# A change to a kernel

A Trainium2 kernel in raw Bass. Each change is traced through the code before it is run; then its result is given, and at the end why.

## The inputs

From the reference program:

~~~python
D_MODEL = 1024
BATCH = 1
SEQ = 256
DEPTH = 1
HEAD_DIM = 64
ROPE_DIM = HEAD_DIM // 4
ROPE_THETA = 500000.0
Q_BLOCK = 128
EPS = 1e-6
NEG_INF = -1e30
FORCED_SCORE = 1e6
NSA_HEADS = 8
NSA_KV_HEADS = 2
NSA_GROUP = NSA_HEADS // NSA_KV_HEADS
CMP_LEN = 32
CMP_STRIDE = 16
CMP_HIDDEN = 128
SLC_BLOCK = 64
SLC_TOPN = 8
WINDOW = 512
DSA_HEADS = 8
KV_LORA = 128
NOPE_DIM = HEAD_DIM - ROPE_DIM
IDX_HEADS = 8
IDX_DIM = 64
IDX_TOPK_MAX = 256
D_FF = ((8 * D_MODEL + 3 * 256 - 1) // (3 * 256)) * 256
IN_SPLITS = (NSA_HEADS * HEAD_DIM,) + (NSA_KV_HEADS * HEAD_DIM,) * 6 + (
    3 * NSA_HEADS, DSA_HEADS * HEAD_DIM, KV_LORA, ROPE_DIM, IDX_HEADS * IDX_DIM, IDX_DIM, IDX_HEADS)
IN_WIDTH = sum(IN_SPLITS)
GRID_W = 64
CTX_LEN = 256
CHUNK = 64
GLA_HEADS = 4
GLA_DK = 64
GLA_DV = 128
GLA_GATE_RANK = 16
GLA_GATE_TAU = 16.0
RET_HEADS = 4
RET_DK = 128
RET_DV = 128
RET_GAMMA_EXP0 = 5
ROPE_BASE = 10000.0
N_EXPERTS = 16
EC_CAPACITY_FACTOR = 2
EXPERT_FF = 1408
N_ADA = 6
def setup_inputs(seed=0):
    out = dict(first_inputs(seed))
    for name, value in second_inputs(seed + 1).items():
        if name != "x":
            out[name + "_2"] = value
    return out
def setup_inputs(seed=0):
    import zlib
    import numpy as np
    out = dict(_drawn_inputs(seed))
    spreads = {}
    factors = {'g_post_mix': 2.863,
     'g_post_ffn': 3.322,
     'cmp_pe': 2.953,
     'cmp_b1': 8.0,
     'cmp_b2': 8.0,
     'g_kv_norm': 3.778,
     'norm1_w_2': 5.189,
     'gla_gate_b_2': 5.672,
     'gla_norm_w_2': 8.0,
     'ret_norm_w_2': 8.0,
     'norm2_w_2': 5.898}
    for name, (base, spread) in spreads.items():
        noise = np.random.default_rng([zlib.crc32(name.encode()), seed]).standard_normal(out[name].shape)
        drawn = base * np.exp(spread * noise) if base else spread * noise
        out[name] = jnp.asarray(drawn.astype(out[name].dtype))
    for name, factor in factors.items():
        out[name] = (out[name] * factor).astype(out[name].dtype)
    return out
~~~

## The kernel

This version passes the check below. Parts that the changes do not touch are left out, as marked.

~~~python
import math
import numpy as np
import concourse.bass as bass
from concourse import mybir
from contextlib import ExitStack
F32 = mybir.dt.float32
U32 = mybir.dt.uint32
R32 = mybir.dt.float32r
ALU = mybir.AluOpType
ACT = mybir.ActivationFunctionType
AX = mybir.AxisListType
# ... lines 12 to 21 stand in the diff
Z_COLS = (1024, 1056)
# ... lines 23 to 27 left out
    for g, (_, w) in enumerate(groups):
# ... lines 29 to 32 left out
DENSE = {"in1": (G_IN1, 8), "out1": (G_OUT, 8), "gu": (G_GU, 8), "dn": (G_OUT, 22), "in2": (G_IN2, 8), "out2": (G_OUT, 8)}
PLAN = {k: dense_plan(*v) for k, v in DENSE.items()}
PLAN_CTX = dense_plan(G_CTX, 8)
def weave(done, counts, needs, main, turns):
    out = []
    while any(done[k] < counts[k] for k in main):
        for k in turns:
            if done[k] < counts[k] and all(done[a] >= n for a, n in needs.get((k, done[k]), ())):
                out.append(k)
                done[k] += 1
    return out
def schedules():
    n = {"p": 3, "f": 40, "0": 18, "1": 18, "i": 24, "d": 7, "c": 14}
    done = dict.fromkeys(n, 0)
    att = weave(done, n, {}, "p", "fp")
    needs = {}
# ... lines 49 to 54 left out
    att += "f" * (n["f"] - done["f"])
    n = {"u": 8, "n": 5}
# ... lines 57 to 67 stand in the diff
def const_table():
# ... lines 69 to 99 left out
    al, bl = a % 64, b % 64
# ... lines 101 to 110 left out
    tt = np.stack([p, p + 128], axis=1)
# ... lines 112 to 117 left out
        at, parts = 0, []
# ... lines 119 to 130 left out
PO = {}
_at = 0
for _n, _w in PCOLS:
    PO[_n] = (_at, _w)
# ... lines 135 to 149 left out
    def sig(self, name, *index):
        engine, lane, *event = name.split()
        key = f"{engine}_{lane}"
        if key not in self.sems:
            self.sems[key] = self.make(f"s_{key}")
        n = self.count[key] = self.count.get(key, 0) + 1
        if event:
            if self.dry:
                assert (name, *index) not in self.value, (name, index)
                self.value[(name, *index)] = n
            assert self.value[(name, *index)] == n, (name, index)
        self.latest[engine] = (self.sems[key], n)
        return self.sems[key], 1
    def at(self, name, *index):
        if self.dry:
            return None, 0
        engine, lane, _ = name.split()
        return self.sems[f"{engine}_{lane}"], self.value[(name, *index)]
# ... lines 168 to 172 left out
    def wait_ge(self, s, v):
        if s is not None and self.met.get(id(s), 0) < v:
            self.met[id(s)] = v
            self.e.wait_ge(s, v)
class Dry:
    def then_inc(self, s, n):
        return self
    def wait_ge(self, s, v):
        pass
# ... lines 182 to 189 left out
def build(nc, D, out, coff):
    ctx = ExitStack()
    with ctx:
# ... lines 193 to 197 left out
        sig, at, prev = book.sig, book.at, book.prev
        ncst = D["consts"].shape[1]
        CT = sb("CT", ncst)
        PT = sb("PT", NPAR)
# ... lines 202 to 207 left out
        ring = sb("ring", NRING)
        arena = sb("arena", ARENA)
        PS = ctx.enter_context(nc.psum_tensor("PS", [128, 8, 512], F32))
        PSF = PS[:, :, :].rearrange("p b n -> p (b n)")
        Xv = X[:, :].rearrange("p (t d) -> p t d", t=2)
        top = [0]
        places = {}
        def al(n):
            o = top[0]
            top[0] += n
            assert top[0] <= ARENA, (top[0], ARENA)
            v = arena[:, o:o + n]
            places[id(v)] = (v, arenaR[:, o:o + n])
            return v
        def rnd(v):
            return places[id(v)][1]
        def two(v):
            return v.rearrange("p (t d) -> p t d", t=2)
        mods2, mc2, affs2, lg = al(2048), al(64), al(48), al(8)
# ... lines 227 to 232 left out
        top[0] = at_start
        pr = al(2 * 2544)
# ... lines 235 to 237 left out
        top[0] = top_pr
        QT, DQT, IQT = al(1024), al(1024), al(1024)
# ... lines 240 to 251 left out
        top[0] = at_start
        Y1, s21, st2 = al(2048), al(8), al(4)
        Y1v = two(Y1)
        top[0] = top_pr
        HH2, gq = al(2048), al(1024)
        SG, SR = arena[:, ARENA - 2048:ARENA - 1024], arena[:, ARENA - 1024:ARENA]
        top[0] = base
        GU, th = al(22 * 256), al(512)
# ... lines 260 to 266 left out
        top[0] = base_c
        Y2, s22, GUH = al(2048), al(8), al(5632)
        Y2v = two(Y2)
        top[0] = bottom2
        hT2 = al(2048)
# ... lines 272 to 274 left out
        junk3, st3 = al(2048), al(4)
        top[0] = base2
        pj = al(2 * 3616)
        pjv = two(pj)
        pjg = al(1024)
        GW2, GBr2 = pjg[:, 0:512], pjg[:, 512:1024]
        OG, OR = pjv[:, :, 512:1024], pjv[:, :, 1568:2080]
# ... lines 282 to 295 stand in the diff
        top[0] = base2
        junkf, st4, YE, AF, s4, AT, m8, MK, RKN = al(2048), al(4), al(4096), al(32), al(8), al(256), al(8), al(32), al(32)
# ... lines 298 to 301 left out
        def C(name, lo=0, hi=None):
            late, o, w = coff[name]
            return (CT2 if late else CT)[:, o + lo:o + (w if hi is None else hi)]
        def PR(name, lo=0, hi=None):
            o, w = PO[name]
# ... lines 307 to 312 stand in the diff
        sinA = C("sinA").rearrange("p (t c) -> p t c", t=2).unsqueeze(2)
        once = {k: sem(f"s_{k}") for k in ("c1", "x", "consts", "par", "ga1m", "ga1f", "ga2m", "ga2f", "b2v", "x2", "gqm", "gqf",
                                           "ctx", "gw", "rlog", "gateb", "consts2", "gw2", "gateb2", "gnorm", "fin", "out")}
        def loaded(name):
            return once[name], 16
# ... lines 318 to 321 left out
        SRC, ORDER = {}, []
# ... lines 323 to 325 left out
        def want_ada(n):
            u = n % 24
            want("ada", n, (D["w_ada"] if n < 24 else D["w_ada_2"])[u], SLOT)
        def want_dense(S, i):
            g, k0, kk = PLAN[S][i]
            n = kk * DENSE[S][0][g][1]
            want(S, i, D["w_" + S][i][:, 0:n], n)
        n_ada = 0
        for n_ada in range(8):
# ... lines 335 to 338 left out
        n_ada = 8
# ... lines 340 to 353 left out
        for k in FFN:
# ... lines 355 to 360 left out
                want("ctx", i, D["w_ctx"][i][:, 0:n], n)
# ... lines 362 to 374 stand in the diff
        for grp in range(4):
# ... lines 376 to 383 left out
                HIGH[S, i] = len(HIGH)
        high_before = {}
        for (S, i), j in HIGH.items():
            high_before[S, i] = next((k for k, v in HIGH.items() if v == j - NHIGH), None)
        PLACE, BEFORE, uses, holder = {}, {}, [0] * (NRAW + NHIGH), [None] * (NRAW + NHIGH)
# ... lines 389 to 395 stand in the diff
            BEFORE[k] = [holder[x] for x in range(s, s + m) if holder[x] is not None]
            for x in range(s, s + m):
                holder[x] = k
        def slot(name, i):
            s, n = PLACE[name, i]
            w = SRC[name, i][1]
            return Slot(ring[:, s * SLOT:s * SLOT + w], ringR[:, s * SLOT:s * SLOT + w], (s_ring[s], 16 * n))
        def high(S, i):
            o = (NRAW + HIGH[S, i] % NHIGH) * SLOT
# ... lines 405 to 410 stand in the diff
                return at("pe cmp mm", i)
# ... lines 412 to 416 left out
        def out_ready(S, g, t):
            last = max(i for i, x in enumerate(PLAN[S]) if x[0] == g)
# ... lines 419 to 424 stand in the diff
            cact, parts = (cact1, ada_parts) if n < 24 else (cact2, ada_parts) if n < 32 else (cact3, ada_parts3)
            return cact.rearrange("p (k m) -> p k m", k=8), parts[:, 256 * (n % 2):256 * (n % 2) + 256]
# ... lines 427 to 433 left out
        def tensor(e):
            w = Waits(e)
            mm = e.matmul
# ... lines 437 to 468 stand in the diff
                    b = banks[k // 2 % len(banks)]
                    w.wait_ge(*at(f"v {S} x0"))
                    w.wait_ge(*at(f"a {S} x1"))
                    for f in free(k):
                        w.wait_ge(*f)
                    for j in (k, k + 1):
                        for t in range(2):
                            i = tr(PS[:, b, 256 * (j % 2) + 128 * t:256 * (j % 2) + 128 * t + 128], two(junk)[:, t, 128 * j:128 * j + 128])
                    i.then_inc(*sig(f"pe {S} tr", k))
                    yield
            def dense(S, xh, xl, bank, free):
                groups, nk = DENSE[S]
                for n, (g, k0, kk) in enumerate(PLAN[S]):
                    wc = groups[g][1]
# ... lines 483 to 730 left out
                def free(g, t):
                    return [at("v nf h", 6), at("a nf h", 4)] if g < 2 else [at("v gu gn", g - 2, t)]
                d = dense("gu", tile(rnd(HH3)), tile(rnd(hT)), lambda g, t: 2 * (g % 2) + t, free)
# ... lines 734 to 740 left out
            def context():
# ... lines 742 to 776 left out
                L, KW = two(CX[:, 0:1024]), CX[:, 1024:2048].rearrange("p (d t n) -> p d t n", d=2, t=2)
# ... lines 778 to 821 left out
            lanes = {"g": ffn(), "c": context()}
            for k in FFN:
# ... lines 824 to 871 stand in the diff
# ... lines 872 to 884 left out
                for d in range(2):
                    for t in range(2):
                        w.wait_ge(*at("v gla ke", 7))
                        w.wait_ge(*at("a gla qs", 7))
                        if d:
                            w.wait_ge(*at("v gla pm", 0, t))
                        for h in range(4):
# ... lines 892 to 899 stand in the diff
                        for d in range(2):
                            w.wait_ge(*at("v gla pm", 1, 1))
                            i = mm(PS[:, 4 + t, 128 * h:128 * h + 128], PM[d][:, 512 * t + 128 * h:512 * t + 128 * h + 128],
                                   pjv[:, t, 512 + 128 * h:640 + 128 * h], start=first, stop=False, skip_group_check=True)
                            first = False
# ... lines 905 to 922 left out
                for k in range(4):
# ... lines 924 to 929 left out
                    if k % 2:
                        i.then_inc(*sig("pe gla ot", k // 2))
# ... lines 932 to 937 stand in the diff
                    for k in range(4):
# ... lines 939 to 946 stand in the diff
                            i.then_inc(*sig("pe ret tr", n, k // 2))
                yield
                for h in range(4):
# ... lines 950 to 958 left out
                    w.wait_ge(*at("v ret pr", h))
# ... lines 960 to 965 stand in the diff
                            mm(PS[:, b, 0:128], p[:, 256 * j + 128 * t:256 * j + 128 * t + 128], pjv[:, j, 2592 + 128 * h:2720 + 128 * h], start=j == 0, stop=j == 1)
                        mm(PS[:, b, 128:384], RQT[:, 256 * h + 128 * t:256 * h + 128 * t + 128], SR[:, 256 * h:256 * h + 256], start=True, stop=True).then_inc(*sig("pe ret o", h, t))
                    yield
                yield
                for k in range(4):
# ... lines 971 to 976 left out
# ... lines 977 to 988 stand in the diff
                pass
# ... lines 990 to 1082 left out
        def vector(e):
            w = Waits(e)
            tt, ts, cp = e.tensor_tensor, e.tensor_scalar, e.tensor_copy
            def stt(o, a, s, b, o0, o1):
                return e.scalar_tensor_tensor(out=o, in0=a, scalar=s, in1=b, op0=o0, op1=o1)
            def chain():
                w.wait_ge(*prev("v"))
            def silu(name, cols, cact, th):
                ov = cact.rearrange("p (k m) -> p k m", k=8)
                m = 32 // len(cols)
                for n, c in enumerate(cols):
                    t8 = th[:, 8 * n:8 * n + 8]
                    w.wait_ge(*at(f"a {name} th", n))
                    stt(t8, t8, 1.0, PR(c), ALU.add, ALU.mult).then_inc(*sig(f"v {name} th", n))
                    chain()
# ... lines 1098 to 1121 stand in the diff
                stt(dst[:, 0:8], mv[:, base_ + 8:base_ + 16, which], 1.0, g, ALU.add, ALU.mult)
                cp(dst[:, 8:16], mv[:, base_:base_ + 8, which]).then_inc(*sig(f"v {S} affine"))
            def norm(S, src, junk, st, banks, aff, dst):
# ... lines 1125 to 1138 left out
            def halves(S, j, hi, lo):
                chain()
                cp(hi, lo[0]).then_inc(*sig(f"v {S} xh", j))
                chain()
                tt(lo[1], lo[0], hi, ALU.subtract).then_inc(*sig(f"v {S} xl", j))
            def pieces(x, o):
                return x[:, o:o + 512], rnd(x)[:, o:o + 512]
            def low(S, n):
                if n < len(PLAN[S]):
                    s = slot(S, n)
                    w.wait_ge(*s.ready)
                    w.wait_ge(*at(f"a {S} hi", n))
                    tt(s.viewr, s.view, high(S, n), ALU.subtract).then_inc(*sig(f"v {S} lo", n))
            def group_end(S, n):
                g, k0, kk = PLAN[S][n]
                return g if k0 + kk == DENSE[S][1] else None
# ... lines 1155 to 1487 left out
            def log_sigmoid(S, dst, x, u):
                chain()
                stt(u, x, -1.0, x, ALU.mult, ALU.max).then_inc(*sig(f"v {S} abs"))
                w.wait_ge(*at(f"a {S} ln"))
                return stt(dst, x, 0.0, u, ALU.min, ALU.subtract)
# ... lines 1493 to 1575 left out
            for t in range(2):
                post("dn", t, Y2v, s22, mods[:, 1024:2048])
# ... lines 1578 to 1584 stand in the diff
            chain()
            for j in range(4):
                cp(rnd(HH4)[:, 512 * j:512 * j + 512], hT2[:, 512 * j:512 * j + 512]).then_inc(*sig("v in2 xh", j))
            w.wait_ge(*at("pe in2 z"))
            chain()
            for j in range(4):
# ... lines 1591 to 1603 stand in the diff
                w.wait_ge(*at("g ret gate", n))
                for t in range(2):
                    for h in range(4):
                        o = O[:, t, 128 * h:128 * h + 128]
# ... lines 1608 to 1633 stand in the diff
                    for t in range(2):
                        w.wait_ge(*at("a gla kn", n))
                        tt(KN[:, d, t, :], EK[n % 2][:, 0:256], pjv[:, t, 256:512], ALU.mult).then_inc(*sig("v gla kn", n))
# ... lines 1637 to 1690 left out
                cp(hT2[:, 0:512], PS[:, 0, :]).then_inc(*sig("v gla ot"))
                yield
            def retention():
# ... lines 1694 to 1704 stand in the diff
                        tt(tv[:, 0], x1, cb, ALU.mult)
# ... lines 1706 to 1739 left out
                for t in range(2):
# ... lines 1741 to 1744 left out
                    ts(sv[:, 0, t, :], sv[:, 0, t, :], 1.0 / 128, None, ALU.mult).then_inc(*sig("v ret"))
                    chain()
                    tt(o4, o4, sv[:, 0, t, :].unsqueeze(2).broadcast_to([128, 4, 128]), ALU.subtract).then_inc(*sig("v ret mean", t))
# ... lines 1748 to 1765 stand in the diff
                w.wait_ge(*out_ready("out2", 1, t))
# ... lines 1767 to 1841 left out
        def scalar(e):
# ... lines 1843 to 1846 left out
            def chain():
                w.wait_ge(*prev("a"))
# ... lines 1849 to 1860 stand in the diff
            def norm(S, src, junk, st, banks, aff, dst, free=()):
# ... lines 1862 to 1868 left out
                for k in range(0, 8, 2):
                    if k % 4 == 0:
# ... lines 1871 to 1874 left out
                        else:
                            for j in (k, k + 1):
                                i = act(dst[:, 256 * j:256 * j + 256], PS[:, b, 256 * (j % 2):256 * (j % 2) + 256], ACT.Identity,
                                        scale=aff[:, j:j + 1], bias=aff[:, 8 + j:9 + j])
                            i.then_inc(*sig(f"a {S} h", k))
                    yield
            def top_half(S, n):
                if n < len(PLAN[S]):
                    s = slot(S, n)
                    w.wait_ge(*s.ready)
                    if high_before[S, n] is not None:
                        w.wait_ge(*used(*high_before[S, n]))
                    act(high(S, n), s.view, ACT.Copy).then_inc(*sig(f"a {S} hi", n))
            def group_end(S, n):
                g, k0, kk = PLAN[S][n]
                return g if k0 + kk == DENSE[S][1] else None
# ... lines 1891 to 2061 left out
            def log_sigmoid(S, u):
                w.wait_ge(*at(f"v {S} abs"))
                act(u, u, ACT.Exp, scale=-1.0).then_inc(*sig(f"a {S} exp"))
                chain()
                act(u, u, ACT.Ln, bias=1.0).then_inc(*sig(f"a {S} ln"))
            def context():
# ... lines 2068 to 2093 left out
                KW = CX[:, 1024:2048].rearrange("p (d t n) -> p d t n", d=2, t=2)
# ... lines 2095 to 2112 left out
            lanes = {"g": ffn(), "c": context()}
# ... lines 2114 to 2127 left out
            w.wait_ge(*at("v ctx pre", 1))
# ... lines 2129 to 2149 stand in the diff
                    w.wait_ge(*ready[t])
                    for h in range(4):
                        chain()
# ... lines 2153 to 2165 stand in the diff
                for d in range(2):
# ... lines 2167 to 2187 left out
                yield
# ... lines 2189 to 2199 stand in the diff
                for h in range(4):
                    act(DM[:, 512 * h:512 * h + 512], C("Rm"), ACT.Exp, scale=lg[:, 4 + h:5 + h])
                    act(TH[:, 512 * h:512 * h + 512], C("Rp"), ACT.Exp, scale=lg[:, h:h + 1]).then_inc(*sig("a ret dm", h))
                yield
                yield
# ... lines 2205 to 2212 stand in the diff
                        w.wait_ge(*at("v ret ga"))
                        act(GAr, GAr, ACT.Exp).then_inc(*sig("a ret ga"))
                    yield
                    yield
                    yield
# ... lines 2218 to 2231 stand in the diff
            for t in range(2):
# ... lines 2233 to 2260 left out
        def gpsimd(e):
            w = Waits(e)
            def chain():
                w.wait_ge(*prev("g"))
# ... lines 2265 to 2289 left out
            for h in range(4):
                dm, t_ = DM[:, 512 * h:512 * h + 512], TH[:, 512 * h:512 * h + 512]
                w.wait_ge(*at("a ret dm", h))
                e.tensor_tensor(dm, dm, t_, ALU.mult).then_inc(*sig("g ret"))
# ... lines 2294 to 2299 stand in the diff
                    th_, gg = TH[:, 512 * (2 * n + t):512 * (2 * n + t) + 512], pjv[:, t, c0:c0 + 512]
                    w.wait_ge(*at("a ret th", n, t))
                    e.tensor_scalar(th_, th_, 0.5, 0.5, ALU.mult, ALU.add).then_inc(*sig("g ret"))
                    chain()
                    e.tensor_tensor(gg, gg, th_, ALU.mult).then_inc(*sig("g ret"))
# ... lines 2305 to 2314 stand in the diff
            w.wait_ge(*at("a nr sq", 1))
# ... lines 2316 to 2319 left out
        def sync(e):
            w = Waits(e)
            for k in ORDER:
                s, _ = PLACE[k]
# ... lines 2324 to 2354 left out
        c0, n = groups[g]
# ... lines 2356 to 2374 left out
    gate, up = I["w_gate_up"][0][:, 0:2816], I["w_gate_up"][0][:, 2816:]
    gu = [x[:, f:f + 256] for f in range(0, 2816, 256) for x in (gate, up)]
# ... lines 2377 to 2436 left out
~~~

## The check

Each version is built for the chip and then run in the instruction-level simulator with its race detector on. The run must end, and the outputs must be finite and agree with the reference within bounds. A version can fail by a data race, a semaphore race, a deadlock, NaN or inf, wrong values, a read of memory that it has not written, or a refusal by the build. The simulator fills memory that was never written with NaN and refuses most reads of bytes that still belong to an earlier tile. The race detector takes semaphore waits and drains, with what follows from them, as order. Queue order serves between TensorE's matmuls and transposes, except in the row-tile case below; on another engine it does not order a compute instruction's write after an earlier compute instruction's read, whatever the distance. It also counts as data races, when nothing orders them, two engines on one PSUM bank and 32-partition quadrant, reads included; two matmuls from different row tiles of one tiling mode into one bank and quadrant; and two Pool instructions in which different Q7 cores both read or both write the same 16 partitions, the cores being counted from each operand's start partition. A wait on an engine's compute instruction covers its earlier compute instructions. Most reads of SBUF or PSUM bytes last written under another tensor's name are refused, padding included.

## Change 1, to the kernel above

~~~diff
--- before.py
+++ after.py
@@ -12,10 +12,11 @@
 SLOT = 2048
 NRAW = 9
 NHIGH = 3
+KEPT = 4
 EPS = 1e-6
 NEG = -1e30
 G_IN1 = [(0, 512), (512, 512), (1024, 512), (1536, 512), (2048, 496)]
-G_IN2 = [(0, 512), (512, 512), (1056, 512), (1568, 512), (2080, 512), (2592, 512), (3104, 512)]
+G_IN2 = [(0, 512), (1568, 512), (2080, 512), (512, 512), (2592, 512), (3104, 512), (1056, 512)]
 G_CTX = [(256, 256), (512, 512), (2080, 512), (2592, 512)]
 G_GU = [(512 * g, 512) for g in range(11)]
 G_OUT = [(0, 512), (512, 512)]
@@ -57,11 +58,10 @@
     nf = list("un") + ["u"] * 7 + ["n"] * 4
     n = {"g": 23, "c": 22}
     ffn = weave(dict.fromkeys(n, 0), n, {}, "gc", "gc")
-    n2 = list("un") + ["u"] * 9 + ["n"] * 4
-    n = {"f": 22, "g": 17, "r": 17}
-    done = dict.fromkeys(n, 0)
-    gla = weave(done, n, {}, "gr", "fgr")
-    gla += "f" * (n["f"] - done["f"])
+    n2 = list("uuunuuuunnnn") + ["u"] * 10
+    n = {"w": 14, "g": 16, "r": 17, "t": 2}
+    needs = {("g", 1): [("w", 3)], ("g", 10): [("w", 9)], ("r", 0): [("w", 6)], ("r", 5): [("w", 11)], ("t", 0): [("w", 12)], ("t", 1): [("w", 14)]}
+    gla = weave(dict.fromkeys(n, 0), n, needs, "wgrt", "wgrt")
     return att, nf, ffn, n2, gla
 ATT, NF, FFN, N2, GLA = schedules()
 LATE = ("Mf", "Mb", "mskf", "mskb", "Rp", "Rm", "cosR", "sinR", "H4")
@@ -282,14 +282,16 @@
         after_pj = top[0]
         HH4 = al(2048)
         top[0] = after_pj
-        RQT, RKT = al(1024), al(1024)
+        top[0] = after_pj + 2048
         SGN = [al(32), al(32)]
         KEf = al(2048)
         Lf, QEf, QS, GAr = al(1024), al(1024), al(64), al(16)
         GZx = al(256)
         assert top[0] <= ARENA - 2048
-        scr = ring[:, NRAW * SLOT:(NRAW + NHIGH) * SLOT]
-        TH, DM, tmpG, gn = scr[:, 0:2048], scr[:, 2048:4096], scr[:, 4096:5120], scr[:, 5120:6144]
+        scr = ring[:, KEPT * SLOT:NRAW * SLOT]
+        TH, DM, RQT, RKT = scr[:, 0:2048], scr[:, 2048:4096], scr[:, 4096:5120], scr[:, 5120:6144]
+        gqT, gkT, PM1, tmpG = scr[:, 6144:6656], scr[:, 6656:7168], scr[:, 7168:8192], scr[:, 8192:9216]
+        EK = [scr[:, 9216:9728], scr[:, 9728:10240]]
         top[0] = after_pj + 2048
         Y3, HH5, HH6 = al(2048), al(1024), al(1024)
         Y3v = two(Y3)
@@ -307,6 +309,7 @@
             return PT[:, o + lo:o + (w if hi is None else hi)]
         ada_parts3, cact3, th3 = PR("wuk"), PR("wuv", 0, 256), PR("wuv", 256, 272)
         GWc, GBrc = PR("wuk"), PR("wuv")
+        gn = PT[:, PO["wuk"][0]:PO["wuk"][0] + 1024]
         GZW = PR("wz").rearrange("p (k n) -> p k n", k=8)
         ident = C("ident")
         cosA = C("cosA").rearrange("p (t c) -> p t c", t=2).unsqueeze(2)
@@ -362,13 +365,11 @@
             seen[k] += 1
         for i in range(len(PLAN["dn"])):
             want_dense("dn", i)
-        for j in range(5):
+        for j in range(16):
             want_ada(n_ada + j)
-        n_ada += 5
+        first_in2 = len(ORDER)
         for i in range(len(PLAN["in2"])):
             want_dense("in2", i)
-        for j in range(11):
-            want_ada(n_ada + j)
         for i in range(len(PLAN["out2"])):
             want_dense("out2", i)
         first_moe = len(ORDER)
@@ -389,7 +390,10 @@
         for k, j in HIGH.items():
             holder[NRAW + j % NHIGH] = k
         for n, k in enumerate(ORDER):
-            s = n % NRAW if n < first_moe else 2 * ((n - first_moe + (first_moe % NRAW + 1) // 2) % ((NRAW + NHIGH) // 2))
+            if n == first_moe:
+                for x in range(KEPT, NRAW):
+                    holder[x] = ("mixer", None)
+            s = n % NRAW if n < first_in2 else (n - first_in2) % KEPT if n < first_moe else (4, 6, 2, 0, 8, 10)[(n - first_moe) % 6]
             m = 1 if n < first_moe else 2
             uses[s] += 1
             PLACE[k] = (s, uses[s])
@@ -405,6 +409,8 @@
             g, k0, kk = PLAN[S][i]
             return ringR[:, o:o + kk * DENSE[S][0][g][1]]
         def used(name, i):
+            if name == "mixer":
+                return at("pe ret ot", 1)
             if name == "ada":
                 return at("pe ada mm", i)
             if name == "w1c":
@@ -419,6 +425,8 @@
             return at(f"pe {S} slot", last) if t else at(f"pe {S} t0", g)
         def tile(x):
             return lambda k, t: x[:, 256 * k + 128 * t:256 * k + 128 * t + 128]
+        def ada_bank(n):
+            return 6 if n > 31 and n % 2 == 0 else 7
         def ada_names(n):
             return ("ada1", "ba1", mc, mods) if n < 24 else ("ada2" if n < 32 else "ada3", "ba2", mc2, mods2)
         def ada_bufs(n):
@@ -437,32 +445,43 @@
             def tr(o, i):
                 k = i.shape[0]
                 return e.transpose(o, i, ident[0:k, 0:k])
-            def ada(n):
+            def ada_mm(n):
                 name = ada_names(n)[0]
-                cact, part = ada_bufs(n)
-                s = slot("ada", n)
+                cact, _ = ada_bufs(n)
+                s, b = slot("ada", n), ada_bank(n)
                 wv = s.view.rearrange("p (k n) -> p k n", k=8)
                 w.wait_ge(*s.ready)
                 w.wait_ge(*at(f"v {name} cact"))
                 if n:
-                    w.wait_ge(*at("v ada out", n - 1))
+                    w.wait_ge(*at("v ada out", n - 1 if n < 33 else n - 2))
                 for k in range(8):
                     j = k % 4
-                    i = mm(PS[32 * j:32 * j + 32, 7, 0:256], cact[:, k, :], wv[:, k, :], start=k < 4, stop=k >= 4, tile_position=(0, 32 * j))
+                    i = mm(PS[32 * j:32 * j + 32, b, 0:256], cact[:, k, :], wv[:, k, :], start=k < 4, stop=k >= 4, tile_position=(0, 32 * j))
                 i.then_inc(*sig("pe ada mm", n))
-                yield
+            def ada_out(n):
+                _, part = ada_bufs(n)
+                b = ada_bank(n)
                 w.wait_ge(*loaded("consts"))
                 w.wait_ge(*at("a ada acc", n))
                 if ada_row(n) is not None:
-                    i = mm(PS[:, 7, 256:512], C("selb"), part, start=True, stop=True)
+                    i = mm(PS[:, b, 256:512], C("selb"), part, start=True, stop=True)
                 else:
                     for c in range(2):
-                        i = mm(PS[:, 7, 256 + 2 * c:258 + 2 * c], part[:, 128 * c:128 * c + 128], C("selc"), start=True, stop=True)
+                        i = mm(PS[:, b, 256 + 2 * c:258 + 2 * c], part[:, 128 * c:128 * c + 128], C("selc"), start=True, stop=True)
                 i.then_inc(*sig("pe ada out", n))
-                yield
             def adas(first, last):
                 for n in range(first, last):
-                    yield from ada(n)
+                    ada_mm(n)
+                    yield
+                    ada_out(n)
+                    yield
+            def adas_ahead(first, last):
+                for n in range(first, last + 1):
+                    if n < last:
+                        ada_mm(n)
+                    if n > first:
+                        ada_out(n - 1)
+                    yield
             def norm(S, junk, banks, free):
                 yield
                 for k in range(0, 8, 2):
@@ -824,48 +843,49 @@
                 next(lanes[k])
             for _ in dense("dn", tile(rnd(GUH)), tile(rnd(GU)), lambda g, t: 2 * t + g, lambda g, t: [at("v gu gn", 10, 0), at("v gu gn", 10, 1)]):
                 pass
-            lanes = {"u": adas(32, 37), "n": norm("n2", junk3, (4, 5, 6), lambda k: [at("a gu gt", 10), at("a ctx sr", 3), at("v ctx sr", 2)] if k < 6 else [at("a n2 h", 0)])}
+            lanes = {"u": adas_ahead(32, 48), "n": norm("n2", junk3, (4, 5), lambda k: [at("a gu gt", 10), at("a ctx sr", 3), at("v ctx sr", 2)] if k < 4 else [at("a n2 h", 0) if k == 4 else at("v n2 h", 2)])}
             for k in N2:
                 next(lanes[k])
             w.wait_ge(*at("v n2 h", 6))
             w.wait_ge(*at("a n2 h", 4))
+            w.wait_ge(*at("v ada out", 46))
             for k in range(8):
                 i = mm(PS[0:32, 6, 0:256], GZW[:, k, :], hT2[:, 256 * k:256 * k + 256], start=k == 0, stop=k == 7)
             i.then_inc(*sig("pe in2 z"))
-            for _ in dense("in2", tile(rnd(HH4)), tile(rnd(hT2)), lambda g, t: 2 * (g % 2) + t,
-                           lambda g, t: [at("v dn y", 0), at("v dn y", 1)] if g < 2 else [at("v in2 ev" if t else "a in2 ev", g - 2)]):
-                pass
+            def w_in2():
+                def free(g, t):
+                    if g:
+                        return [at("v in2 ev" if t else "a in2 ev", g - 1)]
+                    return [at("v ada out", 47) if t else at("v dn y", 1)]
+                yield from dense("in2", tile(rnd(HH4)), tile(rnd(hT2)), lambda g, t: 7 if t else 2, free)
             def gla():
-                gqT, gkT = hT2[:, 0:512], hT2[:, 512:1024]
+                w.wait_ge(*loaded("gw2"))
+                w.wait_ge(*at("v in2 z"))
+                w.wait_ge(*at("v dn y", 1))
+                for t in range(2):
+                    mm(PS[:, t, :], GZx[0:32, 128 * t:128 * t + 128], GW2[0:32, :], start=True, stop=True).then_inc(*sig("pe gla pre", t))
+                yield
                 w.wait_ge(*loaded("consts2"))
                 w.wait_ge(*at("a in2 ev", 0))
                 w.wait_ge(*at("v in2 ev", 0))
-                w.wait_ge(*at("a in2 ev", 6))
-                w.wait_ge(*at("v in2 ev", 6))
+                w.wait_ge(*at("v gla pre", 1))
                 for n, c0 in enumerate((0, 256)):
                     for k in range(2):
                         for t in range(2):
                             i = tr(PS[:, n, 256 * k + 128 * t:256 * k + 128 * t + 128], pjv[:, t, c0 + 128 * k:c0 + 128 * k + 128])
                     i.then_inc(*sig("pe gla qk", n))
                 yield
-                yield
-                w.wait_ge(*loaded("gw2"))
-                w.wait_ge(*at("v in2 z"))
-                for t in range(2):
-                    w.wait_ge(*at("v gla gq"))
-                    w.wait_ge(*at("a gla gk"))
-                    mm(PS[:, t, :], GZx[0:32, 128 * t:128 * t + 128], GW2[0:32, :], start=True, stop=True).then_inc(*sig("pe gla pre", t))
-                yield
                 L = two(Lf)
                 KN = pjv[:, :, 0:512].rearrange("p t (d n) -> p d t n", d=2)
                 KE = KEf.rearrange("p (d h t) -> p d h t", d=2, h=4)
                 QE = QEf.rearrange("p (d c t) -> p d c t", d=2, c=2)
-                PM = [Lf, hT2[:, 0:1024]]
+                PM = [Lf, PM1]
                 n = 0
                 for d in range(2):
                     M = C("Mf") if d == 0 else C("Mb")
                     for t in range(2):
                         w.wait_ge(*at("v gla L"))
+                        w.wait_ge(*(at("a gla gk") if n else at("v gla gq")))
                         if n > 1:
                             w.wait_ge(*at("a gla kn", n - 2))
                         mm(PS[:, n % 2, 0:256], M, L[:, t, 256 * d:256 * d + 256], start=True, stop=True).then_inc(*sig("pe gla kn", n))
@@ -892,8 +912,8 @@
                             i = mm(PS[:, t, 128 * h:128 * h + 128], KE[:, d, h, 128 * t:128 * t + 128], QE[:, d, h // 2, 128 * t:128 * t + 128], start=True, stop=True)
                         i.then_inc(*sig("pe gla sc", d, t))
                     yield
-                w.wait_ge(*at("v n2 h", 6))
-                w.wait_ge(*at("a n2 h", 4))
+                w.wait_ge(*at("a in2 ev", 3))
+                w.wait_ge(*at("v in2 ev", 3))
                 for t in range(2):
                     first = True
                     for h in range(4):
@@ -932,6 +952,8 @@
                 yield
             def retention():
                 yield
+                w.wait_ge(*at("v dn y", 1))
+                w.wait_ge(*at("v in2 z"))
                 yield
                 for n, c0 in enumerate((1568, 2080)):
                     w.wait_ge(*at("v ret ro", 1, 1))
@@ -939,8 +961,6 @@
                         b = 3 if k < 2 else 6
                         if n and k % 2 == 0:
                             w.wait_ge(*(at("v ret tr", 0) if k == 0 else at("a ret tr", 0)))
-                        elif k % 2 == 0:
-                            w.wait_ge(*(at("v in2 z") if k else at("v in2 ev", 5)))
                         for t in range(2):
                             i = tr(PS[:, b, 256 * (k % 2) + 128 * t:256 * (k % 2) + 128 * t + 128], pjv[:, t, c0 + 128 * k:c0 + 128 * k + 128])
                         if k % 2:
@@ -960,6 +980,8 @@
                     p = pjv[:, h % 2, 2080:2592]
                     for t in range(2):
                         b = 6 if t else 3
+                        w.wait_ge(*at("a in2 ev", 4))
+                        w.wait_ge(*at("v in2 ev", 4))
                         if h and t:
                             w.wait_ge(*at("v ret o", h - 1, 1))
                         for j in range(2):
@@ -977,12 +999,14 @@
                     if k % 2:
                         i.then_inc(*sig("pe ret ot", k // 2))
                 yield
-            lanes = {"f": adas(37, 48), "g": gla(), "r": retention()}
+            def gate_tanh():
+                yield
+                yield
+            lanes = {"w": w_in2(), "g": gla(), "r": retention(), "t": gate_tanh()}
             for k in GLA:
                 next(lanes[k])
             hh2 = [tile(rnd(HH5)), tile(rnd(HH6))]
-            ll2 = [tile(rnd(hT2)), tile(rnd(RKT))]
-            for _ in dense("out2", lambda k, t: hh2[k // 4](k % 4, t), lambda k, t: ll2[k // 4](k % 4, t), lambda g, t: 2 * t + g,
+            for _ in dense("out2", lambda k, t: hh2[k // 4](k % 4, t), tile(rnd(hT2)), lambda g, t: 2 * t + g,
                            lambda g, t: [at("v gla ot"), at("a gla ot"), at("v ret ot"), at("a ret ot")]):
                 pass
             for _ in norm("nr", junkf, (4, 5, 6, 7), lambda k: [at("v ada out", 47)]):
@@ -1098,24 +1122,32 @@
                     i = ts(ov[:, :, n * m:n * m + m], t8.unsqueeze(2).broadcast_to([128, 8, m]), 0.5, None, ALU.mult)
                     i.then_inc(*sig(*((f"v {name} cact",) if n == len(cols) - 1 else (f"v {name} part", n))))
             def ada(n):
+                yield
+                ada_out(n)
+                yield
+            def ada_out(n):
                 _, bias, mcol, mrow = ada_names(n)
-                yield
+                b = ada_bank(n)
                 w.wait_ge(*at("pe ada out", n))
                 r = ada_row(n)
                 if r is not None:
                     w.wait_ge(*loaded(("ga1m", "ga1f") [r.start // 1024] if n < 24 else ("ga2m", "ga2f")[r.start // 1024]))
-                    i = tt(mrow[:, r], PS[:, 7, 256:512], mrow[:, r], ALU.add)
+                    i = tt(mrow[:, r], PS[:, b, 256:512], mrow[:, r], ALU.add)
                 else:
                     w.wait_ge(*loaded("c1" if n < 24 else "par"))
                     for z in range(2):
                         c = 2 * (n % 24) + z
                         m = 2 * (c if c < 16 else c - 8)
-                        i = ts(mcol[:, m:m + 2], PS[:, 7, 256 + 2 * z:258 + 2 * z], PR(bias, c, c + 1), None, ALU.add)
+                        i = ts(mcol[:, m:m + 2], PS[:, b, 256 + 2 * z:258 + 2 * z], PR(bias, c, c + 1), None, ALU.add)
                 i.then_inc(*sig("v ada out", n))
-                yield
             def adas(first, last):
                 for n in range(first, last):
                     yield from ada(n)
+            def adas_ahead(first, last):
+                for n in range(first, last + 1):
+                    if n > first:
+                        ada_out(n - 1)
+                    yield
             def affine(S, mcol, base_, which, g, dst):
                 mv = mcol.rearrange("p (n c) -> p n c", c=2)
                 chain()
@@ -1578,7 +1610,7 @@
             silu("ada3", ("c2", "cx"), cact3, th3)
             low("in2", 0)
             low("in2", 1)
-            lanes = {"u": adas(32, 37), "n": norm("n2", Xv, junk3, st3, (4, 5, 6), affs2[:, 0:16], hT2)}
+            lanes = {"u": adas_ahead(32, 48), "n": norm("n2", Xv, junk3, st3, (4, 5), affs2[:, 0:16], hT2)}
             for k in N2:
                 next(lanes[k])
             w.wait_ge(*at("a n2 h", 4))
@@ -1591,13 +1623,18 @@
                 c = slice(512 * j, 512 * j + 512)
                 tt(rnd(hT2)[:, c], hT2[:, c], rnd(HH4)[:, c], ALU.subtract).then_inc(*sig("v in2 xl", j))
             cp(GZx[0:32, :], PS[0:32, 6, 0:256]).then_inc(*sig("v in2 z"))
-            for n in range(len(PLAN["in2"])):
-                low("in2", n + 2)
-                g = group_end("in2", n)
-                if g is not None:
-                    c0, wc = G_IN2[g]
-                    w.wait_ge(*out_ready("in2", g, 1))
-                    cp(pjv[:, 1, c0:c0 + wc], PS[:, 2 * (g % 2) + 1, 0:wc]).then_inc(*sig("v in2 ev", g))
+            def w_in2():
+                for n in range(len(PLAN["in2"])):
+                    low("in2", n + 2)
+                    g = group_end("in2", n)
+                    if g is not None:
+                        c0, wc = G_IN2[g]
+                        w.wait_ge(*out_ready("in2", g, 1))
+                        cp(pjv[:, 1, c0:c0 + wc], PS[:, 7, 0:wc]).then_inc(*sig("v in2 ev", g))
+                    if n == 13:
+                        low("out2", 0)
+                        low("out2", 1)
+                    yield
             def head_norm(S, n, O, c0):
                 sv = SGN[n].rearrange("p (a t h) -> p a t h", a=4, t=2)
                 w.wait_ge(*at(f"g {S} rs"))
@@ -1608,26 +1645,23 @@
                         i = stt(o, o, sv[:, 2, t, h:h + 1], pjv[:, t, c0 + 128 * h:c0 + 128 * h + 128], ALU.mult, ALU.mult)
                 i.then_inc(*sig(f"v {S} hn"))
             def gla():
-                gqT, gkT = hT2[:, 0:512], hT2[:, 512:1024]
-                EK = [hT2[:, 1024:1536], hT2[:, 1536:2048]]
+                L = two(Lf)
+                w.wait_ge(*loaded("gateb2"))
+                for t in range(2):
+                    w.wait_ge(*at("pe gla pre", t))
+                    tt(L[:, t, :], PS[:, t, :], GBr2, ALU.add).then_inc(*sig("v gla pre", t))
+                log_sigmoid("glag", Lf, Lf, QEf).then_inc(*sig("v gla"))
+                chain()
+                ts(Lf, Lf, 1.0 / 16.0, None, ALU.mult).then_inc(*sig("v gla L"))
+                yield
                 w.wait_ge(*loaded("consts2"))
                 w.wait_ge(*at("pe gla qk", 0))
                 cp(gqT, PS[:, 0, :]).then_inc(*sig("v gla gq"))
                 yield
-                yield
-                L = two(Lf)
-                w.wait_ge(*loaded("gateb2"))
-                for t in range(2):
-                    w.wait_ge(*at("pe gla pre", t))
-                    tt(L[:, t, :], PS[:, t, :], GBr2, ALU.add).then_inc(*sig("v gla pre", t))
-                log_sigmoid("glag", Lf, Lf, QEf).then_inc(*sig("v gla"))
-                chain()
-                ts(Lf, Lf, 1.0 / 16.0, None, ALU.mult).then_inc(*sig("v gla L"))
-                yield
                 KE = KEf.rearrange("p (d h t) -> p d h t", d=2, h=4)
                 QE = QEf.rearrange("p (d c t) -> p d c t", d=2, c=2)
                 KN = pjv[:, :, 0:512].rearrange("p t (d n) -> p d t n", d=2)
-                PM = [Lf, hT2[:, 0:1024]]
+                PM = [Lf, PM1]
                 QSv = QS.rearrange("p (d c n) -> p d c n", d=2, c=2)[:, :, :, 0:8]
                 n = 0
                 for d in range(2):
@@ -1694,11 +1728,11 @@
                 cosR = C("cosR").rearrange("p (t c) -> p t c", t=2)
                 sinR = C("sinR").rearrange("p (t c) -> p t c", t=2)
                 w.wait_ge(*loaded("consts2"))
-                w.wait_ge(*at("a in2 ev", 6))
-                for t in range(2):
-                    for n, (c0, tmp) in enumerate(((1568, RKT), (2080, tmpG))):
+                w.wait_ge(*at("a in2 ev", 2))
+                for t in range(2):
+                    for n, c0 in enumerate((1568, 2080)):
                         x = pjv[:, t, c0:c0 + 512].rearrange("p (h d) -> p h d", h=4)
-                        tv = tmp.rearrange("p (f h c) -> p f h c", f=4, h=4)
+                        tv = tmpG.rearrange("p (f h c) -> p f h c", f=4, h=4)
                         cb, sbn = (v[:, t].unsqueeze(1).broadcast_to([128, 4, 64]) for v in (cosR, sinR))
                         x1, x2 = x[:, :, 0:64], x[:, :, 64:128]
                         chain()
@@ -1748,18 +1782,18 @@
                 yield
                 head_norm("ret", 1, OR, 3104)
                 w.wait_ge(*at("pe ret ot", 0))
-                cp(RKT[:, 0:512], PS[:, 3, :]).then_inc(*sig("v ret ot"))
-                yield
-            lanes = {"f": adas(37, 48), "g": gla(), "r": retention()}
+                cp(hT2[:, 1024:1536], PS[:, 3, :]).then_inc(*sig("v ret ot"))
+                yield
+            def gate_tanh():
+                yield
+                yield
+            lanes = {"w": w_in2(), "g": gla(), "r": retention(), "t": gate_tanh()}
             for k in GLA:
                 next(lanes[k])
             affine("nr", mc2, 16, 0, PR("n2"), affs2[:, 16:32])
-            low("out2", 0)
-            low("out2", 1)
             for j in range(4):
                 w.wait_ge(*at("a gla ot" if j < 2 else "a ret ot"))
-                x = pieces(hT2, 512 * j) if j < 2 else pieces(RKT, 512 * j - 1024)
-                halves("out2", j, rnd(HH5 if j < 2 else HH6)[:, 512 * (j % 2):512 * (j % 2) + 512], x)
+                halves("out2", j, rnd(HH5 if j < 2 else HH6)[:, 512 * (j % 2):512 * (j % 2) + 512], pieces(hT2, 512 * j))
             for n in range(4):
                 low("out2", n + 2)
             for t in range(2):
@@ -1849,12 +1883,19 @@
             def silu(name, cols, th):
                 for n, c in enumerate(cols):
                     act(th[:, 8 * n:8 * n + 8], PR(c), ACT.Tanh, scale=0.5).then_inc(*sig(f"a {name} th", n))
-            def ada(n):
+            def ada_acc(n):
                 _, part = ada_bufs(n)
                 w.wait_ge(*at("pe ada mm", n))
-                act(part, PS[:, 7, 0:256], ACT.Copy).then_inc(*sig("a ada acc", n))
-                yield
-                yield
+                act(part, PS[:, ada_bank(n), 0:256], ACT.Copy).then_inc(*sig("a ada acc", n))
+            def ada(n):
+                ada_acc(n)
+                yield
+                yield
+            def adas_ahead(first, last):
+                for n in range(first, last + 1):
+                    if n < last:
+                        ada_acc(n)
+                    yield
             def adas(first, last):
                 for n in range(first, last):
                     yield from ada(n)
@@ -2129,21 +2170,26 @@
             silu("ada3", ("c2", "cx"), th3)
             top_half("in2", 0)
             top_half("in2", 1)
-            lanes = {"u": adas(32, 37), "n": norm("n2", Xv, junk3, st3, (4, 5, 6), affs2[:, 0:16], hT2, [at("v dn x", 0), at("v dn x", 1)])}
+            lanes = {"u": adas_ahead(32, 48), "n": norm("n2", Xv, junk3, st3, (4, 5), affs2[:, 0:16], hT2, [at("v dn x", 0), at("v dn x", 1)])}
             for k in N2:
                 next(lanes[k])
             w.wait_ge(*at("pe n2 tr", 6))
             load("gw2", GW2[0:32, :], D["gate_w"])
             load("gateb2", GBr2, row("gateb"))
-            for n in range(len(PLAN["in2"])):
-                top_half("in2", n + 2)
-                g = group_end("in2", n)
-                if g is not None:
-                    c0, wc = G_IN2[g]
-                    w.wait_ge(*out_ready("in2", g, 0))
-                    act(pjv[:, 0, c0:c0 + wc], PS[:, 2 * (g % 2), 0:wc], ACT.Copy).then_inc(*sig("a in2 ev", g))
-            w.wait_ge(*at("pe in2 slot", len(PLAN["in2"]) - 1))
+            w.wait_ge(*at("pe ada out", 47))
             load("gnorm", gn, row("gnorm"))
+            def w_in2():
+                for n in range(len(PLAN["in2"])):
+                    top_half("in2", n + 2)
+                    g = group_end("in2", n)
+                    if g is not None:
+                        c0, wc = G_IN2[g]
+                        w.wait_ge(*out_ready("in2", g, 0))
+                        act(pjv[:, 0, c0:c0 + wc], PS[:, 2, 0:wc], ACT.Copy).then_inc(*sig("a in2 ev", g))
+                    if n == 13:
+                        top_half("out2", 0)
+                        top_half("out2", 1)
+                    yield
             def squares(S, n, O, T1, ready):
                 sv = SGN[n].rearrange("p (a t h) -> p a t h", a=4, t=2)
                 for t in range(2):
@@ -2153,13 +2199,10 @@
                         i = act(T1[:, 0:128], O[:, t, 128 * h:128 * h + 128], ACT.Square, accum_out=sv[:, 1, t, h:h + 1])
                         i.then_inc(*sig(*((f"a {S} sq",) if t and h == 3 else (f"a {S}",))))
             def gla():
-                gkT = hT2[:, 512:1024]
-                EK = [hT2[:, 1024:1536], hT2[:, 1536:2048]]
+                log_sigmoid("glag", QEf)
+                yield
                 w.wait_ge(*at("pe gla qk", 1))
                 act(gkT, PS[:, 1, :], ACT.Copy).then_inc(*sig("a gla gk"))
-                yield
-                yield
-                log_sigmoid("glag", QEf)
                 yield
                 QSv = QS.rearrange("p (d c n) -> p d c n", d=2, c=2)[:, :, :, 0:8]
                 n = 0
@@ -2189,11 +2232,13 @@
                 w.wait_ge(*at("pe gla ot", 1))
                 act(hT2[:, 512:1024], PS[:, 1, :], ACT.Copy).then_inc(*sig("a gla ot"))
                 yield
-            def gate_tanh(n, c0):
-                for t in range(2):
-                    w.wait_ge(*at("g ret dm", 2 * n + t))
-                    w.wait_ge(*at("v in2 ev", 6))
-                    act(TH[:, 512 * (2 * n + t):512 * (2 * n + t) + 512], pjv[:, t, c0:c0 + 512], ACT.Tanh, scale=0.5).then_inc(*sig("a ret th", n, t))
+            def gate_tanh():
+                for n, c0, g in ((1, 3104, 5), (0, 1056, 6)):
+                    for t in range(2):
+                        w.wait_ge(*at("g ret dm", 2 * n + t))
+                        w.wait_ge(*at("v in2 ev", g))
+                        act(TH[:, 512 * (2 * n + t):512 * (2 * n + t) + 512], pjv[:, t, c0:c0 + 512], ACT.Tanh, scale=0.5).then_inc(*sig("a ret th", n, t))
+                    yield
             def retention():
                 w.wait_ge(*loaded("consts2"))
                 w.wait_ge(*at("v ctx lg"))
@@ -2205,8 +2250,6 @@
                 for n in range(2):
                     w.wait_ge(*at("pe ret tr", n, 1))
                     act((RQT, RKT)[n][:, 512:1024], PS[:, 6, :], ACT.Copy).then_inc(*sig("a ret tr", n))
-                gate_tanh(1, 3104)
-                gate_tanh(0, 1056)
                 yield
                 for h in range(4):
                     if h == 0:
@@ -2218,14 +2261,12 @@
                 squares("ret", 1, OR, RQT[:, 0:128], [at("v ret mean", 0), at("v ret mean", 1)])
                 yield
                 w.wait_ge(*at("pe ret ot", 1))
-                act(RKT[:, 512:1024], PS[:, 6, :], ACT.Copy).then_inc(*sig("a ret ot"))
-                yield
-            lanes = {"f": adas(37, 48), "g": gla(), "r": retention()}
+                act(hT2[:, 1536:2048], PS[:, 6, :], ACT.Copy).then_inc(*sig("a ret ot"))
+                yield
+            lanes = {"w": w_in2(), "g": gla(), "r": retention(), "t": gate_tanh()}
             for k in GLA:
                 next(lanes[k])
-            w.wait_ge(*at("v ret pr", 3))
-            w.wait_ge(*at("g ret gate", 0))
-            for n in range(6):
+            for n in range(2, 4):
                 top_half("out2", n)
             for _ in norm("nr", Xv, junkf, st4, (4, 5, 6, 7), affs2[:, 16:32], hT2, [at("v out2 x", 0), at("v out2 x", 1)]):
                 pass
@@ -2294,6 +2335,10 @@
                 chain()
                 e.tensor_tensor(dm[:, 0:128], dm[:, 0:128], ident, ALU.add)
                 e.tensor_tensor(dm[:, 384:512], dm[:, 384:512], ident, ALU.add).then_inc(*sig("g ret dm", h))
+            w.wait_ge(*at("pe gla qe", 7))
+            w.wait_ge(*at("v gla ke", 7))
+            e.memset(Lf, 0.0)
+            e.memset(PM1, 0.0).then_inc(*sig("g gla pm"))
             w.wait_ge(*loaded("gnorm"))
             for n, c0 in ((1, 3104), (0, 1056)):
                 for t in range(2):
@@ -2305,10 +2350,6 @@
                     chain()
                     i = e.tensor_tensor(gg, gg, gn[:, 512 * n:512 * n + 512], ALU.mult)
                     i.then_inc(*sig(*(("g ret gate", n) if t else ("g ret",))))
-            w.wait_ge(*at("pe gla qe", 7))
-            w.wait_ge(*at("v gla ke", 7))
-            e.memset(Lf, 0.0)
-            e.memset(hT2[:, 0:1024], 0.0).then_inc(*sig("g gla pm"))
             for S, n in (("gla", 0), ("ret", 1)):
                 w.wait_ge(*at(f"a {S} sq"))
                 rstd(S, dst=SGN[n][:, 16:24], ms=SGN[n][:, 8:16], d=128)
~~~

### Trace

1. Hunks in order.
 - Constants: `KEPT = 4`; `G_IN2` reordered: 0:(0), 1:(1568), 2:(2080), 3:(512), 4:(2592), 5:(3104), 6:(1056).
 - Schedules: `N2` has 17 u; `GLA` has lanes w, g, r, t with `needs`.
 - Buffers: `TH`, `DM`, `RQT`, `RKT`, `gqT`, `gkT`, `PM1`, `tmpG`, `EK` move to ring slots 4..8; `gn` moves to `PT`.
 - Ring order: all 16 adas come before in2; in2 and out2 use slots 0..3; MoE slot order is (4,6,2,0,8,10) with a "mixer" holder.
 - PE: `ada_bank` (6/7), `adas_ahead`, n2 banks (4,5), in2 on banks 2 and 7 as lane w, gla pre before qk, new retention waits, `hT2` as the whole out2 low half.
 - Vector: `ada_out`, lane w, gla reorder, one `tmpG`, `hT2` for ret ot.
 - Scalar: `ada_acc`, gnorm wait, lane w, `gate_tanh` as lane t.
 - GpSimd: the memsets move before the gate products.

2. Lane counts. `adas_ahead(32, 48)` yields for n = 32..48, 17 times; `N2` has 3+4+10 = 17 u and 5 n. in2 has 7 groups of 8 k, four k per 2048 slot, so 14 pieces. gla loses one yield on PE, vector and scalar alike: 17 to 16. Counts agree.

3. Do overlapping adas collide? Even n use bank 6, odd n bank 7. mm(32) waits out 31; mm(33) waits out 31; mm(34) waits out 32, the last reader of bank 6. Part n%2 is rewritten by `ada_acc(n)` after mm(n), hence after `v ada out` n-2. At the end, the z matmul in bank 6 waits out 46, and in2 t=1 in bank 7 waits out 47. For earlier users of bank 6, mm(32) waits `v ada3 cact`, which waits `a ada3 th`; both come late on their queues and cover the context reads. Closed.

4. n2 norm banks: k=0→4, 2→5, 4→4, 6→5. k=4 waits `a n2 h` 0 and k=6 waits `v n2 h` 2, the respective evacuators. Closed.

5. in2 banks: t=0 bank 2, t=1 bank 7; group g waits ev g-1 of the same t, and group 0 waits `v dn y` 1 or out 47. gla uses 0, 1, 4, 5 and retention 3, 6. pre waits `v dn y` 1; qk waits `v gla pre` 1; kn n=0 waits `v gla gq` and n=1 waits `a gla gk`. Closed.

6. Scratch in slots 4..8: TH 0:2048, DM to 4096, RQT and RKT to 6144, gqT and gkT to 7168, PM1 to 8192, tmpG to 9216, EK to 10240 = 5·2048, an exact fit. Are the adas finished there? Scalar waits `pe ada out` 47 before gnorm, hence before DM and TH. tmpG follows `a in2 ev` 2, a later scalar instruction. The first MoE load waits `pe ret ot` 1, behind `head_norm`, which waits the gate and rstd chains. Closed. `gn` replaces parts and possibly cact after `pe ada out` 47; the `PCOLS` widths are left out.

7. GLA order by hand, one w per turn. g0 falls in turn 1, g1 in turn 3 (w≥3), g2 in 4, g9 in 11, g10 in 12, g15 in 17. r0 falls in turn 6, r5 in 11, r6 in 12, r16 in 22. t0 falls in turn 12 (w = 12) and t1 in turn 14, each last in its turn. Deadlock? The memset waits on `pe gla qe` 7 and `v gla ke` 7; its consumers in g come later. The gates need t1 in turn 14, and the final gla step is in turn 17. No cycle appears.

8. Data groups. qk waits ev 0 of both engines; gla o waits ev 3 of both; ret o waits ev 4 of both. The rope waits `a in2 ev` 2, and `chain()` covers vector's own half. With a single `tmpG`, `chain()` opens each trip, so its earlier readers are covered as far as shown. Closed.

9. Lane t on scalar remains. Group 5 ends at piece 11, turn 12. There scalar issues `act(pjv[:, 0, c0:c0 + wc], PS[:, 2, 0:wc], ACT.Copy).then_inc(*sig("a in2 ev", g))`, writing pjv t=0 columns 3104:3616. Later in that turn `gate_tanh` reads the same bytes on scalar: `act(TH[...], pjv[:, t, c0:c0 + 512], ACT.Tanh, scale=0.5)` with t=0. What orders that read after the write?
 - `at("g ret dm", 2)` depends on `a ret dm` from turn 6, before the write.
 - `at("v in2 ev", 5)` is vector's copy of t=1. Vector waited on `out_ready("in2", 5, 1)`, a PE signal, and on `a in2 hi` 13. Scalar issued that top half before ev 5 in the same trip, so it does not cover ev 5.
 - There is no `chain()` and no `a in2 ev` wait in `gate_tanh`.

10. Could a scalar wait in between cover it? Between w11 and t0 come g10 and r6. Retention on scalar has three yields per h from r3, so r6 is h=1 with nothing issued; only h=0 waits `v ret ga`. PE first waits `a in2 ev` 5 at the start of group 6, piece 12, turn 13: too late. Squares, which holds a `chain()`, appears to stand one step before `pe gla ot`, at g14, turn 16; the body of g10 is left out.

11. The t1 trip repeats the question. `a in2 ev` 6 is issued at w13, turn 14. Then `top_half("out2", 0)` and `top_half("out2", 1)` wait on slots and on in2 pieces 11 and 12, which reach at most `a in2 ev` 5. t1 then reads pjv[:, 0, 1056:1568] after `v in2 ev` 6, again only vector's half. g12 is left out, and r8 issues nothing on scalar.

12. Did the removed form cover this? There `gate_tanh` followed scalar's wait on `pe ret tr` n=1, which follows `v ret ro`, and vector's rope waited `a in2 ev` 6. So scalar's own write had completed through that loop. The rope now waits only ev 2, and the gates moved into another lane, so that path is gone. The Trainium skill's vector engine page measures a same-engine read after write as unsafe without a semaphore and says one intervening op removed it there; it gives no such measurement for two ACTIVATEs through a plain tile. Between compute instructions the check accepts queue order only for TensorE's matmuls and transposes, except in the row-tile case, so it does not close this for scalar.

13. Out2: `hT2` quarters are written by gla ot (turn 17) and ret ot (turn 22), after PE waits that follow all in2 reads. `halves` opens with `chain()` and waits `a gla ot` or `a ret ot`. Closed.

14. Weighing: banks, ring slots and lane counts hold. The open place is scalar reading its own in2 eviction in `gate_tanh`, twice, with only vector's eviction awaited; nothing printed orders it. Only left-out scalar steps g10 and g12 could hide it. The forecast is a data race on pjv t=0.

Verdict before the run: it fails with a data race (chance of passing: 21 in 100).

### Result

The version deadlocked.

~~~text
DeadlockException: Deadlock detected!
simulate(): machine quiescent with 26 timeline(s) still parked — deadlock:
  core 0 I-1227: parked on SemWait { wait: SyncWait { sync_type: semaphore, id: 122, ant_name: Some("s_ring0"), wait_mode: sem_ge_imm, wait_value: Some(208), wait_reg: None }, receive_overhead_ns: 8 }
  core 0 I-244: parked on SemWait { wait: SyncWait { sync_type: semaphore, id: 134, ant_name: Some("s_pe_ada"), wait_mode: sem_ge_imm, wait_value: Some(68), wait_reg: None }, receive_overhead_ns: 0 }
  core 0 I-2633: parked on SemWait { wait: SyncWait { sync_type: semaphore, id: 122, ant_name: Some("s_ring0"), wait_mode: sem_ge_imm, wait_value: Some(208), wait_reg: None }, receive_overhead_ns: 11 }
  core 0 I-5530: parked on SemWait { wait: SyncWait { sync_type: semaphore, id: 188, ant_name: Some("s_a_ada"), wait_mode: sem_ge_imm, wait_value: Some(33), wait_reg: None }, receive_overhead_ns: 29 }
  core 0 I-611: parked on SemWait { wait: SyncWait { sync_type: semaphore, id: 208, ant_name: Some("s_a_n2"), wait_mode: sem_ge_imm, wait_value: Some(2), wait_reg: None }, receive_overhead_ns: 35 }
[cut]
~~~

## Trying a fix

Two engines are parked on `s_ring0` >= 208, the 13th load of slot 0. Likely these are scalar's `top_half("in2", 0)` and vector's `low("in2", 0)`, both placed before the lanes of `adas_ahead`. TensorE has issued mm 32 and 33 and waits for `s_a_ada` 33, acc 32, which scalar has not reached. Per ada `s_pe_ada` counts mm and out: 64 after ada 31, then mm 32, mm 33, out 32, mm 34 = 68. Sync's wait for 68 is thus ada 43 reusing ada 34's slot among `NRAW = 9`. The change queued all 16 adas before in2, so piece 0 cannot load before they progress. A repair can start the ada lanes first. Moving the four preloads behind them keeps the new ring order. Trace steps 9 and 11 name a separate unordered read, mended too.

~~~diff
--- before.py
+++ after.py
@@ -1609,9 +1609,9 @@
                 post("dn", t, Y2v, s22, mods[:, 1024:2048])
             silu("ada3", ("c2", "cx"), cact3, th3)
-            low("in2", 0)
-            low("in2", 1)
             lanes = {"u": adas_ahead(32, 48), "n": norm("n2", Xv, junk3, st3, (4, 5), affs2[:, 0:16], hT2)}
             for k in N2:
                 next(lanes[k])
+            low("in2", 0)
+            low("in2", 1)
             w.wait_ge(*at("a n2 h", 4))
             chain()
@@ -2169,9 +2169,9 @@
             w.wait_ge(*at("v ctx pre", 1))
             silu("ada3", ("c2", "cx"), th3)
-            top_half("in2", 0)
-            top_half("in2", 1)
             lanes = {"u": adas_ahead(32, 48), "n": norm("n2", Xv, junk3, st3, (4, 5), affs2[:, 0:16], hT2, [at("v dn x", 0), at("v dn x", 1)])}
             for k in N2:
                 next(lanes[k])
+            top_half("in2", 0)
+            top_half("in2", 1)
             w.wait_ge(*at("pe n2 tr", 6))
             load("gw2", GW2[0:32, :], D["gate_w"])
@@ -2237,4 +2237,5 @@
                     for t in range(2):
                         w.wait_ge(*at("g ret dm", 2 * n + t))
+                        w.wait_ge(*at("a in2 ev", g))
                         w.wait_ge(*at("v in2 ev", g))
                         act(TH[:, 512 * (2 * n + t):512 * (2 * n + t) + 512], pjv[:, t, c0:c0 + 512], ACT.Tanh, scale=0.5).then_inc(*sig("a ret th", n, t))
~~~

All 16 ada weights can now be loaded, used and evacuated without an in2 piece; in2 0 and 1 follow, and their halves are made before TensorE's first in2 piece. The added wait names an earlier scalar eviction, so it closes no cycle. The dry pass would recount any shifted values. The main risk is a second fault in the left-out `gla` or `retention` steps, or lost cover from the moved waits. That keeps the odds moderate. Chance of passing: 66 in 100.

The patched version passed the check.

The run confirms that the deadlock is gone and no other fault shows; the patched version was not run on a chip. The patch cures the fault and keeps all 16 adas ahead of in2. It gives up preparing the halves of in2 pieces 0 and 1 before the n2 lanes. The added `a in2 ev` wait was never tested alone, so the run does not prove the race. That the two engines parked on `s_ring0` are scalar and vector was marked likely before the run. The pass bears it out, because the patch otherwise only moves their four preloads, and an added wait cannot end a deadlock.

## Why change 1 failed

The rule comes from the message: a cycle of semaphore waits. An engine must not wait for a load when that load, or one queued ahead of it, must first wait for a slot that is freed only through that engine's own later instructions.

Before the change five adas preceded in2 in `ORDER`. In2 pieces 0 and 1 were then the sixth and seventh loads counted from ada 32, within the nine slots, so no ada from 32 on had to be used before they arrived.

The debugging page of the Trainium skill names unsatisfiable waits as a hang cause, so a chip would hang too.

The trace in hindsight. Step 7 asked about deadlock only inside `GLA`, and step 6 asked only whether the adas were finished before the slots were reused. The trace did not follow `ORDER` against the calls before the lanes. Step 1 listed "all 16 adas come before in2" and never returned to it. The trace thus assumed that the in2 loads could arrive before scalar had run `ada_acc` for any of these adas. `NRAW = 9` against 16 adas, with `w.wait_ge(*s.ready)` in both helpers, shows that they cannot. Step 14's statement that the ring slots hold was therefore false, and the forecast of a data race named a fault that this run did not report.

The race in steps 9 to 12 was not tested, because the machine stopped first. In the patched version `gate_tanh` waits on `a in2 ev` before each read, which settles the question for the printed lines but does not prove that the race would have been reported.

To carry over. When loads into a ring are reordered, count the loads ahead of the first one that an engine waits on. If they fill or exceed the slots, check that their consumers do not need an instruction queued behind that wait.
